# A change to a kernel

A Trainium2 kernel in raw Bass. Each change is traced through the code before it is run; then its result is given, and at the end why.

## The inputs

From the reference program:

~~~python
D_MODEL = 1024
BATCH = 1
SEQ = 1024
DEPTH = 2
N_MIXERS = 4
BLOCK = 128
CONV_K = 4
ROPE_THETA = 10000.0
EPS = 1e-6
LN_EPS = 1e-5
DEEPNORM_ALPHA = (2 * DEPTH) ** 0.25
DEEPNORM_BETA = (8 * DEPTH) ** -0.25
GDN_HEADS = 8
GDN_DK = 128
GDN_DV = 128
GDN_CHUNK = 64
GDN_QK = GDN_HEADS * GDN_DK
GDN_V = GDN_HEADS * GDN_DV
GDN_CONV = 2 * GDN_QK + GDN_V
GDN_IN = GDN_CONV + GDN_V + 2 * GDN_HEADS
SWA_HEADS = 16
SWA_KV_HEADS = 2
SWA_HD = 64
SWA_WINDOW = 128
SWA_Q = SWA_HEADS * SWA_HD
SWA_KV = SWA_KV_HEADS * SWA_HD
SWA_IN = SWA_Q + 2 * SWA_KV + SWA_Q
FOX_HEADS = 16
FOX_HD = 64
FOX_W = FOX_HEADS * FOX_HD
FOX_IN = 4 * FOX_W + FOX_HEADS
MLSTM_HEADS = 8
MLSTM_DQK = 64
MLSTM_DV = 128
MLSTM_CHUNK = 64
MLSTM_QKW = MLSTM_HEADS * MLSTM_DQK
MLSTM_V = MLSTM_HEADS * MLSTM_DV
MLSTM_IN = 2 * MLSTM_QKW + 3 * MLSTM_V + 2 * MLSTM_HEADS
kernel_name = "hybrid_interleaved_gdn_swa_fox_mlstm"
~~~

The reference program's inputs, by name, type and shape:

~~~text
x: float32 [1, 1024, 1024]
a_w_in: float32 [1, 1024, 4112]
a_conv: float32 [1, 4, 3072]
a_a_log: float32 [1, 8]
a_dt_bias: float32 [1, 8]
a_norm_g: float32 [1, 128]
a_w_out: float32 [1, 1024, 1024]
b_w_in: float32 [1, 1024, 2304]
b_sinks: float32 [1, 16]
b_w_out: float32 [1, 1024, 1024]
c_w_in: float32 [0, 1024, 4112]
c_f_bias: float32 [0, 16]
c_q_norm: float32 [0, 64]
c_k_norm: float32 [0, 64]
c_w_out: float32 [0, 1024, 1024]
d_w_in: float32 [0, 1024, 4112]
d_conv: float32 [0, 4, 1024]
d_gate_bias: float32 [0, 16]
d_norm_g: float32 [0, 128]
d_w_out: float32 [0, 1024, 1024]
ln_g: float32 [2, 1024]
ln_b: float32 [2, 1024]
~~~

## The kernel

This version passes the check below. Parts that the changes do not touch are left out, as marked.

~~~python
from contextlib import ExitStack
import numpy as np
import concourse.bass as bass
from concourse import mybir
F32 = mybir.dt.float32
F32R = mybir.dt.float32r
ALU = mybir.AluOpType
ACT = mybir.ActivationFunctionType
P = 128
SEQ = 1024
DM = 1024
NT = SEQ // P
NK = DM // P
HALF = 512
ALPHA = float(4 ** 0.25)
EPS = 1e-6
LN_EPS = 1e-5
NEG = -1e30
GH = 8
CONV_K = 4
QKV_TILES = 3 * GH
TILES = QKV_TILES + GH
GDN_IN = 4112
GATE_COL = 128 * TILES
QKV_GROUPS = 2 * QKV_TILES
SH = 16
HD = 64
KVH = 2
SWA_Z0 = 1280
SCALE = HD ** -0.5
UNITS = SH // 4 * NT
WR = 10
SLICES = 3 * NK
PASSES = 3
GROUP = NK * PASSES
STEP = 6
AT_OUT = (0.11, 0.12, 0.14)
AT_TOKEN, AT_TOKEN_STEP = (0.16, 0.22), 0.014
AT_MATRIX, AT_MATRIX_STEP = 0.28, 0.018
AT_INVERSE, AT_INVERSE_STEP = 0.45, 0.02
AT_SCAN, AT_SCAN_STEP = 0.55, 0.023
LAST_INVERSE, LAST_SCAN, LAST_SCAN_STEP = 0.18, 0.28, 0.028
def plan(p):
    if p < GH:
        groups = list(range(6 * p, 6 * p + 6))
    elif p < GH + 2:
        groups = list(range(QKV_GROUPS + GH * (p - GH), QKV_GROUPS + GH * (p - GH + 1)))
    else:
        groups = []
    last = 2 * TILES - 2
    events = []
    for i, g in enumerate(groups):
        t0 = GROUP * i
        for q in range(0, GROUP, STEP):
            events.append((t0 + q, 0, ("mm", g, q)))
        end = t0 + GROUP - 0.5
        events.append((end, 1, ("end", g, 0)))
        if g % 2 == 0 and g // 2 + 1 < TILES:
            events.append((t0 + 4, 1, ("weights", g // 2 + 1, 0)))
            if g // 2 + 2 < TILES:
                events.append((t0 + 16, 1, ("fetch", g // 2 + 2, 0)))
        if g % 2 == 0 and g // 2 + 1 < TILES:
            events.append((t0 + 9, 1, ("low", g // 2 + 1, 0)))
        for k in range(5 if g < QKV_GROUPS else 2):
            if g < last:
                events.append((end + 0.2 + k * 4.2, 2, ("piece", g, k)))
            elif k == 0:
                events.append((end + 0.2, 2, ("piece", g, k)))
    span = GROUP * max(len(groups), 1)
    slots = []
    if 0 <= p - 3 < GH:
        slots += [(AT_OUT[0], ("OF", 0)), (AT_OUT[1], ("OS", 0)), (AT_OUT[2], ("OT", 0))]
    if 0 <= p - 1 < GH:
        for i in range(2):
            slots += [(AT_TOKEN[i], ("T", i))]
            slots += [(AT_TOKEN[i] + AT_TOKEN_STEP * (q + 0.5), ("TA", 4 * i + q)) for q in range(4)]
        slots += [(AT_MATRIX + AT_MATRIX_STEP * c, ("M", c)) for c in range(NT + 1)]
    for r in (p - 3, p - 2):
        if 0 <= r < GH:
            inverse, scan, step = (AT_INVERSE, AT_SCAN, AT_SCAN_STEP) if r < GH - 1 else \
                                  (LAST_INVERSE, LAST_SCAN, LAST_SCAN_STEP)
            items = [(inverse + AT_INVERSE_STEP * i, ("L", i - 1) if i else ("X", 0)) for i in range(5)]
            items += [(scan + step * (3 * c + i), ("ABC"[i], c)) for c in range(NT) for i in range(3)]
            shift = p - 2 - r
            slots += [(at - shift, (n, c, r)) for at, (n, c) in items if 0 <= at - shift < 1]
    for at, item in slots:
        events.append((at * span, 3, (item + (0,))[:3]))
    events.sort(key=lambda e: (e[0], e[1]))
    out = [e[2] for e in events]
    if p == GH + 2:
        out += [("piece", last, 1), ("piece", last + 1, 1)]
    return out
PLANS = [plan(p) for p in range(GH + 3)]
class Link:
    def __init__(self, eng, sem):
        self.eng, self.sem, self.n = eng, sem, 0
    def next(self, ins):
        ins.then_inc(self.sem, 1)
        self.n += 1
    def wait(self):
        self.eng.wait_ge(self.sem, self.n)
def hybrid_trunk(nc, x, a_w_in, a_conv, a_a_log, a_dt_bias, a_norm_g, a_w_out, b_w_in, b_sinks, b_w_out,
# ... lines 103 to 106 left out
    blocks_in = nc.dram_tensor("blocks_in", [2, NT * 4, 32, 32], F32).ap()
    blocks_out = nc.dram_tensor("blocks_out", [2, NT * 4, 32, 32], F32).ap()
    ctx = ExitStack()
    with ctx:
        def sem(name):
            return ctx.enter_context(nc.semaphore(name))
        def sbuf(stack, name, shape, dt=F32):
            return stack.enter_context(nc.sbuf_tensor(name, shape, dt))
        ps = ctx.enter_context(nc.psum_tensor("ps", [P, 8, HALF], F32))
# ... lines 116 to 122 left out
        vT = sbuf(st, "vT", [P, SEQ])
        k_dec = [sbuf(st, f"k_dec{i}", [P, NT, P]) for i in range(2)]
        v_tok = [sbuf(st, f"v_tok{i}", [P, NT, P]) for i in range(2)]
        aT = [sbuf(st, f"aT{i}", [P, NT, P]) for i in range(2)]
        nT = [sbuf(st, f"nT{i}", [P, NT, P]) for i in range(2)]
# ... lines 128 to 142 left out
        decay = [sbuf(st, f"decay{i}", [P, P]) for i in range(2)]
        blocks = sbuf(st, "blocks", [32, 32, 32])
        rank1 = sbuf(st, "rank1", [32, 256])
        tri = sbuf(st, "tri", [P, P])
        causal = sbuf(st, "causal", [P, P])
        sc = {n: sbuf(st, "sc_" + n, [P, GH, NT]) for n in
              ("beta", "g", "gc", "exp", "nexp", "kdec", "elast", "ssk", "ssq", "cj", "ncj", "rk", "aq", "sso")}
        bias2 = sbuf(st, "bias2", [P, 2, GH])
        convw = sbuf(st, "convw", [P, CONV_K, QKV_TILES])
        norm_g = sbuf(st, "norm_g", [P, 1])
        sq_junk = sbuf(st, "sq_junk", [P, 2, P])
        sso_junk = sbuf(st, "sso_junk", [P, 2, P])
        gates = vT[0:16, :]
        conv_rows = qT[0][0:CONV_K, :]
        gt = conv[:, :].rearrange("p (a h c) -> p a h c", a=8, h=GH)
        st.close()
        st = ExitStack()
# ... lines 160 to 208 left out
        s_wlo = sem("s_wlo")
        s_group = sem("s_group")
        s_gev = sem("s_gev")
        s_gtr = sem("s_gtr")
        s_gd = sem("s_gd")
        s_ga = sem("s_ga")
        s_gc = sem("s_gc")
        s_halo = sem("s_halo")
        s_evac = sem("s_evac")
        s_tap = sem("s_tap")
        s_th = sem("s_th")
        s_silu = sem("s_silu")
        s_zth = sem("s_zth")
        s_zt = sem("s_zt")
        s_gated = sem("s_gated")
        s_dve = sem("s_dve")
        s_act = sem("s_act")
        s_tr = sem("s_tr")
        s_sq = sem("s_sq")
        s_tev = sem("s_tev")
        s_ak = sem("s_ak")
        s_rk = sem("s_rk")
        s_vs = sem("s_vs")
        s_gcr = sem("s_gcr")
        s_dp = sem("s_dp")
        s_dt = sem("s_dt")
        s_kk = sem("s_kk")
        s_m = sem("s_m")
        s_pin = sem("s_pin")
        s_pb = sem("s_pb")
        s_pool = sem("s_pool")
        s_inv = sem("s_inv")
        s_pout = sem("s_pout")
        s_xt = sem("s_xt")
        s_xr = sem("s_xr")
# ... lines 244 to 252 left out
        s_su = sem("s_su")
        s_av = sem("s_av")
        s_state = sem("s_state")
        s_o = sem("s_o")
        s_sso = sem("s_sso")
        s_of = sem("s_of")
        s_fs = sem("s_fs")
        s_oscaled = sem("s_oscaled")
        s_ot = sem("s_ot")
        s_otev = sem("s_otev")
        s_out = sem("s_out")
        L = []
# ... lines 265 to 301 left out
        def bank_free(eng, g):
            if g < 0:
                eng.wait_ge(s_gev, g + 3)
            elif g < QKV_GROUPS:
                eng.wait_ge(s_evac, g + 1)
            else:
                eng.wait_ge(s_zt, g - QKV_GROUPS + 1)
        def channel_tile(w):
            return (w % 3) * GH + w // 3 if w < QKV_TILES else w
        @block.sync
        def _(sp):
# ... lines 313 to 319 left out
            for h in range(GH):
# ... lines 321 to 324 left out
                sp.wait_ge(s_pin, 64 * (h + 1))
                sp.dma_start(blocks[:, :, :], blocks_in[h % 2]).then_inc(s_pb, 16)
                sp.wait_ge(s_inv, h + 1)
                sp.dma_start(blocks_out[h % 2], blocks[:, :, :]).then_inc(s_pout, 16)
                sp.wait_ge(s_pout, 16 * (h + 1))
                if h:
# ... lines 331 to 336 left out
            def out_stage(i):
                s = L[i]
                if i == 0:
                    sp.wait_ge(s_gated, 2 * GH)
                else:
                    sp.wait_ge(s_bg, NK)
# ... lines 343 to 382 left out
        def _(pool):
# ... lines 384 to 399 left out
            for h in range(GH):
                pool.wait_ge(s_pb, 16 * (h + 1))
                for m in range(30, 0, -1):
# ... lines 403 to 408 left out
                    inner.wait()
                flat = blocks[:, :, :].rearrange("p a b -> p (a b)")
                pool.memset(flat[:, 0:1024:33], 1.0).then_inc(s_inv, 1)
            if stop == 0:
# ... lines 413 to 427 left out
        def _(pe):
# ... lines 429 to 446 left out
            def project(g, q):
                w, b = g // 2, g % 2
                if q == 0:
                    pe.wait_ge(s_whi, w + 2)
                    pe.wait_ge(s_wlo, w + 2)
                    if g >= 0:
                        bank_free(pe, g - 2)
                for i in range(q, q + STEP):
                    k, j = i // PASSES, i % PASSES
                    lhs = (w_hi, w_hi, w_lo)[j][w % 2]
                    rhs = (act_hi, act_lo, act_hi)[j]
                    mm = pe.matmul(ps[:, g % 2, :], lhs[:, k, :], rhs[:, k, HALF * b:HALF * (b + 1)],
                                   start=(i == 0), stop=(i == GROUP - 1))
                if q + STEP == GROUP:
                    mm.then_inc(s_group, 1)
            for g in (-2, -1):
                for q in range(0, GROUP, STEP):
                    project(g, q)
            pe.wait_ge(s_gev, 2)
# ... lines 466 to 468 left out
            pe.wait_ge(s_gd, 3)
            g_all = sc["g"][:, :, :].rearrange("p h c -> p (h c)")
            pe.matmul(ps[:, 3, 128:192], tri[:, :], g_all, start=True, stop=True)
            pe.matmul(ps[:, 3, 192:256], tri[:, P - 1:P].broadcast_to([P, P]), g_all,
                      start=True, stop=True).then_inc(s_gc, 1)
            def token_major(h, i):
                if i == 0:
                    pe.wait_ge(s_silu, 6 * (h + 1))
                    if h >= 1:
                        pe.wait_ge(s_m, NT * h)
                    if h >= 2:
                        pe.wait_ge(s_xl, 2 * (h - 1))
                        pe.wait_ge(s_otev, 2 * (h - 1))
                if 2 * h + i > 0:
                    pe.wait_ge(s_tev, 2 * h + i)
                for bank, src in ((6, qT[h % 3]), (7, kT[h % 3]), (5, vT)):
                    for c in range(4):
                        mm = pe.transpose(ps[:, bank, c * P:(c + 1) * P],
                                          src[:, (4 * i + c) * P:(4 * i + c + 1) * P], ident[:, :])
                mm.then_inc(s_tr, 1)
            def scores(h, c):
                if c == 0:
                    pe.wait_ge(s_tev, 2 * h + 2)
                else:
                    pe.wait_ge(s_dp, NT * h + c)
                pe.matmul(ps[:, 7, 0:P], sc["g"][:, h, c:c + 1].broadcast_to([P, P]), tri[:, :],
                          start=True, stop=True).then_inc(s_gcr, 1)
                if c >= 2:
                    pe.wait_ge(s_m, NT * h + c - 1)
                bank = 5 + c % 2
                cut = slice(c * P, (c + 1) * P)
                pe.matmul(ps[:, bank, 0:P], kT[h % 3][:, cut], kT[h % 3][:, cut], start=True, stop=True)
                pe.matmul(ps[:, bank, P:2 * P], kT[h % 3][:, cut], qT[h % 3][:, cut],
                          start=True, stop=True).then_inc(s_kk, 1)
            def level(h, i):
                n = nT[h % 2]
                if i == 0:
                    pe.wait_ge(s_xr, h + 1)
                    pe.wait_ge(s_m, NT * min(h + 2, GH))
                    if h >= 1:
                        pe.wait_ge(s_otev, 2 * h)
# ... lines 510 to 535 left out
            def with_state(h, c):
                if c == 0:
                    return
                cut = slice(c * P, (c + 1) * P)
                pe.wait_ge(s_state, 7 * h + c)
                pe.wait_ge(s_o, NT * h + c)
                pe.matmul(ps[:, 2, 0:P], kT[h % 3][:, cut], state[:, :], start=True, stop=True).then_inc(s_ks, 1)
                if 7 * h + c - 1 > 0:
                    pe.wait_ge(s_oq, 7 * h + c - 1)
                pe.matmul(ps[:, 3, 0:P], qT[h % 3][:, cut], state[:, :], start=True, stop=True).then_inc(s_qs, 1)
            def solve(h, c):
                if c == 0:
                    pe.wait_ge(s_xl, 2 * h + 2)
                    pe.wait_ge(s_vs, h + 1)
                    rhs = v_tok[h % 2][:, 0, :]
                else:
                    pe.wait_ge(s_resid, 7 * h + c)
                    rhs = resid[:, :]
                if 7 * h + c > 0:
                    pe.wait_ge(s_oq, 7 * h + c)
                pe.matmul(ps[:, 3, P:2 * P], xT[:, c, :], rhs, start=True, stop=True).then_inc(s_y, 1)
            def update(h, c):
                pe.wait_ge(s_vnew, NT * h + c + 1)
                if c == 0 and h >= 1:
                    pe.wait_ge(s_o, NT * h)
                if c < NT - 1:
                    pe.matmul(ps[:, 4, 0:P], k_dec[h % 2][:, c, :], v_new[:, :], start=True, stop=True)\
                      .then_inc(s_su, 1)
                pe.matmul(ps[:, 2, P:2 * P], aT[h % 2][:, c, :], v_new[:, :], start=True, stop=True)\
                  .then_inc(s_av, 1)
            def transpose_out(h):
                pe.wait_ge(s_oscaled, h + 1)
                pe.wait_ge(s_m, NT * min(h + 2, GH))
                for b in range(2):
                    for c in range(4):
                        mm = pe.transpose(ps[:, 5 + b, c * P:(c + 1) * P], o_tok[:, 4 * b + c, :], ident[:, :])
                    mm.then_inc(s_ot, 1)
# ... lines 573 to 592 left out
                def turn(t):
                    pe.wait_ge(s["ln"], t + 1)
                    for b in range(2):
                        n = 2 * t + b
                        if n >= 4:
                            pe.wait_ge(s["xlo"], n - 3)
                        for k in range(4):
                            mm = pe.transpose(ps[:, 4 + n % 4, k * P:(k + 1) * P],
                                              tok[:, t, (4 * b + k) * P:(4 * b + k + 1) * P], ident[:, :])
                        mm.then_inc(s["xtr"], 1)
# ... lines 603 to 641 left out
            def turn_tokens(n):
                pe.wait_ge(q_rope, n + 1)
                if n >= 2:
                    pe.wait_ge(q_tev, n - 1)
                for c in range(2 if n < NT else 4):
                    mm = pe.transpose(ps[:, 2 + n % 2, c * P:(c + 1) * P], qr[:, n % 2, c * P:(c + 1) * P], ident[:, :])
                mm.then_inc(q_tr, 1)
# ... lines 649 to 655 left out
            def logits(u):
                jj, n = u // NT, u % NT
                if u >= 1:
                    pe.wait_ge(s_logit, u)
                for i in range(4):
                    r = 64 * (i % 2)
                    mm = pe.matmul(ps[:, 2 + i % 2, 256 * (i // 2):256 * (i // 2 + 1)],
                                   bT[r:r + 64, 2 * jj + i // 2, n * P:(n + 1) * P],
                                   kd[r:r + 64, jj // 2, n * P:(n + 2) * P], start=True, stop=True)
                mm.then_inc(s_s, 1)
# ... lines 666 to 680 left out
            def turn_probs(u):
                pe.wait_ge(s_norm, u + 1)
                for w, done in ((0, s_pe0), (1, s_pe1)):
                    if u >= 1:
                        pe.wait_ge(done, u)
                    for i in range(4):
                        mm = pe.transpose(ps[:, 4 + w, i * P:(i + 1) * P], logit[:, u % 2, i, w * P:(w + 1) * P],
                                          ident[:, :])
                    mm.then_inc(s_pt, 1)
# ... lines 690 to 712 left out
        def _(act):
            own = Link(act, s_act)
            def fetch(w):
                if w >= 0:
                    act.wait_ge(s_wlo, w + 1)
                if w < 0:
                    act.dma_start(w_raw[:, :, 0:16], wa_tiles[:, :, GATE_COL:GDN_IN]).then_inc(s_wraw, 16)
                else:
                    c0 = P * channel_tile(w)
                    act.dma_start(w_raw[:, :, :], wa_tiles[:, :, c0:c0 + P]).then_inc(s_wraw, 16)
            def high(w):
                act.wait_ge(s_wraw, 16 * (w + 2))
                if w >= 1:
                    act.wait_ge(s_group, 2 * w)
                act.activation(w_hi[w % 2][:, :, :], w_raw[:, :, :], ACT.Copy).then_inc(s_whi, 1)
            fetch(-1)
            act.wait_ge(s_const, 5)
            high(-1)
            for n in range(2 * NT):
                act.wait_ge(s_xtr, n + 1)
                t, b = n // 2, n % 2
                act.activation(act_hi[:, 4 * b:4 * b + 4, t * P:(t + 1) * P],
                               ps[:, 4 + n % 4, :].rearrange("p (k q) -> p k q", k=4), ACT.Copy).then_inc(s_xhi, 1)
                if n == 1:
                    fetch(0)
            high(0)
            fetch(1)
            for b in range(2):
                act.wait_ge(s_group, b + 1)
                act.activation(gates[:, HALF * b:HALF * (b + 1)], ps[0:16, b, :], ACT.Copy).then_inc(s_gev, 1)
            act.wait_ge(s_gd, 1)
            act.activation(gt[:, 4], gt[:, 0], ACT.Exp).then_inc(s_ga, 1)
# ... lines 745 to 750 left out
            act.activation(sc["exp"][:, :, :], sc["gc"][:, :, :], ACT.Exp).then_inc(s_ga, 1)
            act.activation(sc["kdec"][:, :, :], gt[:, 1], ACT.Exp).then_inc(s_ga, 1)
            act.activation(sc["elast"][:, :, :], gt[:, 0], ACT.Exp).then_inc(s_ga, 1)
            def evacuate(g):
                b = g % 2
                act.wait_ge(s_group, g + 3)
                if g >= QKV_GROUPS:
                    if g == QKV_GROUPS:
                        act.wait_ge(s_silu, QKV_GROUPS)
                    else:
                        act.wait_ge(s_zt, g - QKV_GROUPS)
                    act.activation(th[:, :], ps[:, b, :], ACT.Tanh, scale=0.5).then_inc(s_zth, 1)
                    return
                if g >= 2:
                    act.wait_ge(s_tap, g - 1)
                    act.wait_ge(s_halo, g // 2)
                if b:
                    act.wait_ge(s_evac, g)
                    act.activation(xs[:, 1, 0:CONV_K - 1], xs[:, 0, HALF:HALF + CONV_K - 1], ACT.Copy)\
                       .then_inc(s_halo, 1)
                act.activation(xs[:, b, CONV_K - 1:], ps[:, b, :], ACT.Copy).then_inc(s_evac, 1)
            def gate_tanh(g):
                act.wait_ge(s_tap, g + 1)
                if g:
                    act.wait_ge(s_silu, g)
                act.activation(th[:, :], conv[:, :], ACT.Tanh).then_inc(s_th, 1)
            def token_major(h, c):
                i, q = c // 4, c % 4
                if q == 0:
                    act.wait_ge(s_tr, 2 * h + i + 1)
                    if h >= 2:
                        act.wait_ge(s_av, NT * (h - 1))
                kc = ps[:, 7, q * P:(q + 1) * P]
                n = 2 * (NT * h + c)
                if n >= 2:
                    act.wait_ge(s_sq, n - 1)
                act.activation(sq_junk[:, 0, :], ps[:, 6, q * P:(q + 1) * P], ACT.Square,
                               accum_out=sc["ssq"][:, h, c:c + 1]).then_inc(s_sq, 1)
                if n >= 2:
                    act.wait_ge(s_sq, n)
                act.activation(sq_junk[:, 1, :], kc, ACT.Square, accum_out=sc["ssk"][:, h, c:c + 1])\
                   .then_inc(s_sq, 1)
                act.activation(k_dec[h % 2][:, c, :], kc, ACT.Copy, scale=sc["kdec"][:, h, c:c + 1])
                if q == 3:
                    act.activation(v_tok[h % 2][:, 4 * i:4 * i + 4, :],
                                   ps[:, 5, :].rearrange("p (c q) -> p c q", c=4), ACT.Copy).then_inc(s_tev, 1)
            def squares(h, c):
                act.wait_ge(s_o, NT * h + c + 1)
                if NT * h + c >= 2:
                    act.wait_ge(s_sso, NT * h + c - 1)
                act.activation(sso_junk[:, c % 2, :], o_tok[:, c, :], ACT.Square, accum_out=sc["sso"][:, h, c:c + 1])\
                   .then_inc(s_sso, 1)
            for p, events in enumerate(PLANS):
                h, o = p - 1, p - 3
                for kind, a, b in events:
                    r = b
                    if kind == "end":
                        evacuate(a)
                    elif kind == "piece" and a < QKV_GROUPS and b == 3:
                        gate_tanh(a)
                    elif kind == "weights":
                        high(a)
                    elif kind == "fetch":
                        fetch(a)
                    elif kind == "TA":
                        token_major(h, a)
                    elif kind == "OF":
                        act.wait_ge(s_of, o + 1)
                        act.activation(sc["sso"][:, o, :], sc["sso"][:, o, :], ACT.Sqrt).then_inc(s_fs, 1)
                    elif kind == "OT":
                        for q in range(2):
                            act.wait_ge(s_ot, 2 * o + q + 1)
                            act.activation(tok[:, o, HALF * q:HALF * (q + 1)], ps[:, 5 + q, :], ACT.Copy)\
                               .then_inc(s_otev, 1)
                    elif kind == "M":
                        if a == 1:
                            act.wait_ge(s_ak, h + 1)
                            act.activation(sc["rk"][:, h, :], sc["rk"][:, h, :], ACT.Sqrt).then_inc(s_rk, 1)
                        if a < NT:
                            act.wait_ge(s_dp, NT * h + a + 1)
                            act.activation(decay[a % 2][:, :], decay[a % 2][:, :], ACT.Exp).then_inc(s_dt, 1)
                    elif kind == "L" and a == 0:
                        act.wait_ge(s_lv, 4 * r + 1)
                        src = ps[:, 6, 0:256].rearrange("p (c j) -> p c j", c=NT)
                        act.activation(uT[32:64, :, 0:32], src[32:64], ACT.Copy)
                        act.activation(uT[96:128, :, 0:32], src[96:128], ACT.Copy).then_inc(s_ut, 1)
                    elif kind == "L" and a == 2:
                        act.wait_ge(s_lv, 4 * r + 3)
                        act.activation(uT[64:128, :, :], ps[64:128, 6, :].rearrange("p (c j) -> p c j", c=NT),
                                       ACT.Copy).then_inc(s_ut, 1)
                    elif kind == "A" and a >= 1:
                        act.wait_ge(s_qs, 7 * r + a)
                        act.activation(q_state[:, :], ps[:, 3, 0:P], ACT.Copy, scale=sc["exp"][:, r, a:a + 1])\
                           .then_inc(s_oq, 1)
                        squares(r, a - 1)
                    elif kind == "B":
                        act.wait_ge(s_y, NT * r + a + 1)
                        act.activation(v_new[:, :], ps[:, 3, P:2 * P], ACT.Copy, scale=sc["cj"][:, r, a:a + 1])\
                           .then_inc(s_vnew, 1)
                    elif kind == "C" and a == NT - 1:
                        squares(r, a)
            def out_stage(i):
# ... lines 853 to 858 left out
                for k in range(NK):
                    if i == 0:
                        act.wait_ge(s_gated, 2 * (k + 1))
                    else:
                        act.wait_ge(s_bg, k + 1)
                    act.activation(act_hi[:, k, :], src[:, k, :], ACT.Copy).then_inc(s["ohi"], 1)
                    if k == 0:
                        act.wait_ge((s_gated, s_bg)[i], (2 * GH, NK)[i])
                    act.wait_ge(s["wr"][k % 2], 16 * (k // 2 + 1))
                    act.activation(wo_hi[:, k, :], wo_raw[:, k % 2, :], ACT.Copy).then_inc(s["wohi"], 1)
                def high_x(t):
                    for b in range(2):
                        n = 2 * t + b
                        act.wait_ge(s["xtr"], n + 1)
                        act.activation(act_hi[:, 4 * b:4 * b + 4, t * P:(t + 1) * P],
                                       ps[:, 4 + n % 4, :].rearrange("p (k q) -> p k q", k=4), ACT.Copy)\
                           .then_inc(s["xhi"], 1)
                for t in range(NT):
                    act.wait_ge(s["st"], t + 1)
                    act.activation(mv[:, t % 2, 3:4], mv[:, t % 2, 2:3], ACT.Sqrt).then_inc(s["sqrt"], 1)
                    if i == 0 and t >= 1:
                        high_x(t - 1)
# ... lines 881 to 886 left out
            def high_slice(n):
                w = 256 if n < NK else HALF
                act.wait_ge(q_raw[n % 2], 16 * (n // 2 + 1))
                if n >= WR:
                    act.wait_ge(q_group, NT * ((n - WR) // NK + 1))
                act.activation(ws_hi[:, n % WR, 0:w], ws_raw[:, n % 2, 0:w], ACT.Copy).then_inc(q_hi, 1)
            for n in range(WR):
                high_slice(n)
# ... lines 895 to 908 left out
            def high_gate(j):
                act.wait_ge(z_rawd, 16 * (j + 1))
                if j >= 2:
                    act.wait_ge(z_group, 2 * (j - 1))
                act.activation(z_hi[j % 2][:, :, :], z_raw[:, :, :], ACT.Copy).then_inc(z_his, 1)
            high_gate(0)
            for u in range(UNITS + 2):
# ... lines 916 to 928 left out
                if u < UNITS and u % 2:
                    g = u // 2
                    act.wait_ge(z_group, g + 1)
                    if g:
                        act.wait_ge(z_t, g)
                    act.activation(zt[:, :], ps[:, g % 2, :], ACT.Tanh, scale=0.5).then_inc(z_th, 1)
                if u % 4 == 1 and u // 4 + 1 < NK:
                    high_gate(u // 4 + 1)
            out_stage(1)
        @block.vector
        def _(dve):
            own = Link(dve, s_dve)
            def low(w):
                dve.wait_ge(s_whi, w + 2)
                dve.tensor_tensor(w_lo[w % 2][:, :, :], w_raw[:, :, :], w_hi[w % 2][:, :, :].bitcast(F32),
                                  ALU.subtract).then_inc(s_wlo, 1)
# ... lines 945 to 958 left out
            own.next(dve.tensor_tensor(gt[:, 1], lg[:, GH:2 * GH, :],
                                       bias2[:, 0, :].unsqueeze(2).broadcast_to([P, GH, NT]), ALU.add))
            dve.tensor_scalar(gt[:, 0], lg[:, 0:GH, :], -1.0, 80.0, ALU.mult, ALU.min).then_inc(s_gd, 1)
            own.wait()
            own.next(dve.tensor_scalar(gt[:, 2], gt[:, 1], -1.0, None, ALU.mult))
            own.wait()
            dve.tensor_tensor(gt[:, 3], gt[:, 1], gt[:, 2], ALU.min).then_inc(s_gd, 1)
            dve.wait_ge(s_ga, 3)
            own.next(dve.scalar_tensor_tensor(gt[:, 2], gt[:, 1], 0.0, gt[:, 6], ALU.max, ALU.add))
            own.next(dve.tensor_scalar(gt[:, 7], gt[:, 4], 1.0, None, ALU.add))
            own.wait()
            dve.scalar_tensor_tensor(sc["g"][:, :, :], gt[:, 2], -1.0,
                                     bias2[:, 1, :].unsqueeze(2).broadcast_to([P, GH, NT]), ALU.mult, ALU.mult)\
               .then_inc(s_gd, 1)
            own.next(dve.reciprocal(sc["beta"][:, :, :], gt[:, 7]))
            dve.wait_ge(s_gc, 1)
            gcp = ps[:, 3, 128:192].rearrange("p (h c) -> p h c", h=GH)
            glp = ps[:, 3, 192:256].rearrange("p (h c) -> p h c", h=GH)
            dve.tensor_copy(sc["gc"][:, :, :], gcp).then_inc(s_gd, 1)
            dve.tensor_copy(gt[:, 0], glp).then_inc(s_gd, 1)
# ... lines 979 to 983 left out
            def piece(g, k):
                w, b = g // 2, g % 2
                if g >= QKV_GROUPS:
                    zacc = xs[:, b, CONV_K - 1:]
                    z = g - QKV_GROUPS
                    if k == 0:
                        dve.wait_ge(s_zth, z + 1)
                        dve.wait_ge(s_tap, QKV_GROUPS)
                        if z >= 2:
                            dve.wait_ge(s_gated, z - 1)
                        dve.scalar_tensor_tensor(zacc, th[:, :], 1.0, ps[:, b, :], ALU.add, ALU.mult).then_inc(s_zt, 1)
                    else:
                        dve.wait_ge(s_zt, z + 1)
# ... lines 997 to 1010 left out
                elif k < CONV_K:
                    own.wait()
                    ins = dve.scalar_tensor_tensor(conv[:, :], xs[:, b, k:k + HALF], convw[:, k, tile:tile + 1], conv[:, :],
                                                   ALU.mult, ALU.add)
                    if k == CONV_K - 1:
                        ins.then_inc(s_tap, 1)
                    else:
                        own.next(ins)
                else:
                    dve.wait_ge(s_th, g + 1)
                    kind = w % 3
                    if kind == 2:
                        if h >= 1:
                            dve.wait_ge(s_tr, 2 * h)
                        dst = vT
                    else:
                        if h >= 3:
                            dve.wait_ge(s_y, NT * (h - 2))
                        dst = (qT, kT)[kind][h % 3]
                    dve.scalar_tensor_tensor(dst[:, HALF * b:HALF * (b + 1)], th[:, :], 1.0, conv[:, :],
                                             ALU.add, ALU.mult).then_inc(s_silu, 1)
            def scalars(h):
                dve.wait_ge(s_tev, 2 * h + 2)
                dve.tensor_scalar(sc["rk"][:, h, :], sc["ssk"][:, h, :], EPS, None, ALU.add).then_inc(s_ak, 1)
                dve.wait_ge(s_ak, h + 1)
                own.next(dve.tensor_scalar(sc["ssk"][:, h, :], sc["ssk"][:, h, :], EPS, None, ALU.add))
                own.wait()
                own.next(dve.reciprocal(sc["ssk"][:, h, :], sc["ssk"][:, h, :]))
                own.next(dve.tensor_scalar(sc["aq"][:, h, :], sc["ssq"][:, h, :], EPS, P * EPS, ALU.add, ALU.mult))
                own.wait()
                own.next(dve.tensor_tensor(sc["cj"][:, h, :], sc["ssk"][:, h, :], sc["beta"][:, h, :], ALU.mult))
                own.wait()
                own.next(dve.tensor_scalar(sc["ncj"][:, h, :], sc["cj"][:, h, :], -1.0, None, ALU.mult))
            def exponents(h, c):
                dve.wait_ge(s_gcr, NT * h + c + 1)
                if NT * h + c >= 2:
                    dve.wait_ge(s_m, NT * h + c - 1)
                dve.scalar_tensor_tensor(decay[c % 2][:, :], ps[:, 7, 0:P], sc["gc"][:, h, c:c + 1], causal[:, :],
                                         ALU.subtract, ALU.min).then_inc(s_dp, 1)
            def matrices(h, c):
                dve.wait_ge(s_dt, NT * h + c + 1)
                dve.wait_ge(s_kk, NT * h + c + 1)
                bank = 5 + c % 2
                if c == 0:
                    own.wait()
                own.next(dve.scalar_tensor_tensor(nT[h % 2][:, c, :], ps[:, bank, 0:P], sc["ncj"][:, h, c:c + 1],
                                                  decay[c % 2][:, :], ALU.mult, ALU.mult))
                dve.tensor_tensor(aT[h % 2][:, c, :], ps[:, bank, P:2 * P], decay[c % 2][:, :], ALU.mult)\
                   .then_inc(s_m, 1)
            for p, events in enumerate(PLANS):
                h, o = p - 1, p - 3
                for kind, a, b in events:
                    r = b
                    if kind == "piece":
                        piece(a, b)
                    elif kind == "low":
                        low(a)
                    elif kind == "OF":
                        dve.wait_ge(s_sso, NT * (o + 1))
                        dve.scalar_tensor_tensor(sc["sso"][:, o, :], sc["sso"][:, o, :], 1.0 / P, sc["aq"][:, o, :],
                                                 ALU.mult, ALU.add).then_inc(s_of, 1)
                    elif kind == "OS":
                        dve.wait_ge(s_fs, o + 1)
                        own.next(dve.reciprocal(sc["aq"][:, o, :], sc["sso"][:, o, :]))
                        own.wait()
                        dve.tensor_tensor(o_tok[:, :, :], o_tok[:, :, :],
                                          sc["aq"][:, o, :].unsqueeze(2).broadcast_to([P, NT, P]), ALU.mult)\
                           .then_inc(s_oscaled, 1)
                    elif kind == "M":
                        if a == 0:
                            scalars(h)
                        if a < NT:
                            exponents(h, a)
                        if a >= 1:
                            matrices(h, a - 1)
                        if a == NT:
                            dve.wait_ge(s_rk, h + 1)
                            dve.tensor_tensor(v_tok[h % 2][:, :, :], v_tok[h % 2][:, :, :],
                                              sc["rk"][:, h, :].unsqueeze(2).broadcast_to([P, NT, P]), ALU.mult)\
                               .then_inc(s_vs, 1)
                    elif kind == "X":
                        dve.wait_ge(s_xt, 64 * (r + 1))
                        if r >= 1:
                            dve.wait_ge(s_ot, 2 * r)
                        dve.memset(xr[0:32, :, 32:64], 0.0)
                        dve.transpose(xr[0:32, :, 0:32], xT[0:32, :, 0:32])
                        dve.transpose(xr[32:64, :, 32:64], xT[32:64, :, 32:64])
                        dve.transpose(xr[64:96, :, 0:32], xT[64:96, :, 64:96]).then_inc(s_xr, 1)
                    elif kind == "L" and a == 1:
                        dve.wait_ge(s_lv, 4 * r + 2)
                        src = ps[:, 7, 0:256].rearrange("p (c j) -> p c j", c=NT)
                        dve.tensor_copy(xT[0:32, :, 32:64], src[0:32])
                        dve.tensor_copy(xT[64:96, :, 96:128], src[64:96])
                        dve.tensor_copy(xr[32:64, :, 0:32], src[32:64]).then_inc(s_xl, 1)
                    elif kind == "L" and a == 3:
# ... lines 1106 to 1108 left out
                    elif kind == "A" and a >= 1:
                        dve.wait_ge(s_ks, 7 * r + a)
                        if a == 1:
                            dve.wait_ge(s_vs, r + 1)
                        dve.scalar_tensor_tensor(resid[:, :], ps[:, 2, 0:P], sc["nexp"][:, r, a:a + 1],
                                                 v_tok[r % 2][:, a, :], ALU.mult, ALU.add).then_inc(s_resid, 1)
                    elif kind == "C":
                        if a < NT - 1:
# ... lines 1117 to 1119 left out
                            else:
                                dve.wait_ge(s_state, 7 * r + a)
                                dve.scalar_tensor_tensor(state[:, :], state[:, :], sc["elast"][:, r, a:a + 1],
                                                         ps[:, 4, 0:P], ALU.mult, ALU.add).then_inc(s_state, 1)
                        dve.wait_ge(s_av, NT * r + a + 1)
                        if a == 0:
                            dve.tensor_copy(o_tok[:, 0, :], ps[:, 2, P:2 * P]).then_inc(s_o, 1)
                        else:
                            dve.wait_ge(s_oq, 7 * r + a)
                            dve.tensor_tensor(o_tok[:, a, :], ps[:, 2, P:2 * P], q_state[:, :], ALU.add)\
                               .then_inc(s_o, 1)
            def out_stage(i):
# ... lines 1132 to 1141 left out
                def low_x(t):
                    for b in range(2):
                        n = 2 * t + b
                        dve.wait_ge(s["xhi"], n + 1)
                        cut = (slice(None), slice(4 * b, 4 * b + 4), slice(t * P, (t + 1) * P))
                        dve.tensor_tensor(act_lo[cut], ps[:, 4 + n % 4, :].rearrange("p (k q) -> p k q", k=4),
                                          act_hi[cut].bitcast(F32), ALU.subtract).then_inc(s["xlo"], 1)
                dve.wait_ge(s["params"], 32)
                for t in range(NT):
# ... lines 1151 to 1159 left out
                    for half in range(2):
                        cut = slice(HALF * half, HALF * (half + 1))
                        dve.scalar_tensor_tensor(yr[:, q, cut], x_old[:, cut], ALPHA, ps[:, 2 * q + half, :],
                                                 ALU.mult, ALU.add).then_inc(s["yev"], 1)
                    for half in range(2):
                        dve.wait_ge(s["yev"], 2 * t + half + 1)
# ... lines 1166 to 1168 left out
                    own.wait()
                    dve.tensor_scalar(mv[:, q, 2:3], mv[:, q, 1:2], LN_EPS, None, ALU.add).then_inc(s["st"], 1)
                    dve.wait_ge(s["sqrt"], t + 1)
                    own.next(dve.reciprocal(mv[:, q, 3:4], mv[:, q, 3:4]))
# ... lines 1173 to 1178 left out
                    dst = tok[:, t, :] if i == 0 else yr[:, q, :]
                    dve.tensor_tensor(dst, yr[:, q, :], lnb[:, :], ALU.add).then_inc(s["ln"], 1)
                    if i == 0 and t >= 1:
                        low_x(t - 1)
# ... lines 1183 to 1188 left out
            def low_slice(n):
                w = 256 if n < NK else HALF
                dve.wait_ge(q_hi, n + 1)
                dve.tensor_tensor(ws_lo[:, n % WR, 0:w], ws_raw[:, n % 2, 0:w], ws_hi[:, n % WR, 0:w].bitcast(F32),
                                  ALU.subtract).then_inc(q_lo, 1)
# ... lines 1194 to 1196 left out
            for n in range(3 * NT):
# ... lines 1198 to 1220 left out
                if bl == 0:
                    dst = qr[:, n % 2, 0:2 * w].rearrange("p (h e d) -> p h e d", h=KVH, e=2)
                    own.next(dve.tensor_tensor(dst[:, :, 0, :], a, b, ALU.add))
                    dve.tensor_tensor(dst[:, :, 1, :], a, b, ALU.add).then_inc(q_rope, 1)
                else:
                    dve.tensor_tensor(qr[:, n % 2, :].rearrange("p (h d) -> p h d", h=heads), a, b, ALU.add)\
                       .then_inc(q_rope, 1)
            def low_gate(j):
                dve.wait_ge(z_his, j + 1)
                dve.tensor_tensor(z_lo[j % 2][:, :, :], z_raw[:, :, :], z_hi[j % 2][:, :, :].bitcast(F32),
                                  ALU.subtract).then_inc(z_los, 1)
            low_gate(0)
            dve.wait_ge(q_c, 6)
            for u in range(UNITS + 2):
# ... lines 1235 to 1290 left out
                if u < UNITS and u % 2:
# ... lines 1292 to 1296 left out
                    dve.scalar_tensor_tensor(zg[:, j % 2, HALF * b:HALF * (b + 1)], zt[:, :], 1.0, ps[:, g % 2, :],
                                             ALU.add, ALU.mult).then_inc(z_t, 1)
                if u % 4 == 1 and u // 4 + 1 < NK:
                    low_gate(u // 4 + 1)
            out_stage(1)
_INS = ["x", "a_w_in", "a_conv", "a_a_log", "a_dt_bias", "a_norm_g", "a_w_out", "b_w_in", "b_sinks", "b_w_out",
        "ln_g", "ln_b"]
def rope_tables():
    half = HD // 2
    inv = np.float32(10000.0) ** (-np.arange(half, dtype=np.float32) / np.float32(half))
    ang = np.arange(SEQ, dtype=np.float32)[:, None] * inv[None, :]
    cos, sin = np.cos(ang), np.sin(ang)
    return (np.concatenate([cos, cos], axis=1).astype(np.float32),
            np.concatenate([-sin, sin], axis=1).astype(np.float32))
def kernel(**inputs):
# ... lines 1312 to 1317 left out
    for name, a in named:
        arrays[f"in_{name}"] = a
        args.append(nc.dram_tensor(f"in_{name}", a.shape, mybir.dt.from_np(a.dtype), kind="ExternalInput").ap())
    args.append(nc.dram_tensor("out_0", (1, SEQ, DM), F32, kind="ExternalOutput").ap())
# ... lines 1322 to 1325 left out
~~~

## The check

Each version is built for the chip and then run in the instruction-level simulator with its race detector on. The run must end, and the outputs must be finite and agree with the reference within bounds. A version can fail by a data race, a semaphore race, a deadlock, NaN or inf, wrong values, a read of memory that it has not written, or a refusal by the build. The simulator fills memory that was never written with NaN and refuses most reads of bytes that still belong to an earlier tile. The race detector takes semaphore waits and drains, with what follows from them, as order. Queue order serves between TensorE's matmuls and transposes, except in the row-tile case below; on another engine it does not order a compute instruction's write after an earlier compute instruction's read, whatever the distance. It also counts as data races, when nothing orders them, two engines on one PSUM bank and 32-partition quadrant, reads included; two matmuls from different row tiles of one tiling mode into one bank and quadrant; and two Pool instructions in which different Q7 cores both read or both write the same 16 partitions, the cores being counted from each operand's start partition. A wait on an engine's compute instruction covers its earlier compute instructions. Most reads of SBUF or PSUM bytes last written under another tensor's name are refused, padding included.

## Change 1, to the kernel above

~~~diff
--- before.py
+++ after.py
@@ -33,13 +33,13 @@
 SLICES = 3 * NK
 PASSES = 3
 GROUP = NK * PASSES
-STEP = 6
-AT_OUT = (0.11, 0.12, 0.14)
-AT_TOKEN, AT_TOKEN_STEP = (0.16, 0.22), 0.014
-AT_MATRIX, AT_MATRIX_STEP = 0.28, 0.018
-AT_INVERSE, AT_INVERSE_STEP = 0.45, 0.02
-AT_SCAN, AT_SCAN_STEP = 0.55, 0.023
-LAST_INVERSE, LAST_SCAN, LAST_SCAN_STEP = 0.18, 0.28, 0.028
+STEP = 3
+AT_ROOTS, AT_SCALE, AT_OUT = 0.175, 0.185, 0.2
+AT_TOKEN = (0.215, 0.25)
+AT_MATRIX, AT_MATRIX_STEP = 0.29, 0.02
+AT_BLOCKS, AT_INVERSE, AT_INVERSE_STEP = 0.4, 0.465, 0.02
+AT_SCAN, AT_SCAN_STEP = 0.54, 0.026
+LAST_BLOCKS, LAST_INVERSE, LAST_SCAN, LAST_SCAN_STEP = 0.21, 0.23, 0.32, 0.028
 def plan(p):
     if p < GH:
         groups = list(range(6 * p, 6 * p + 6))
@@ -68,18 +68,20 @@
                 events.append((end + 0.2, 2, ("piece", g, k)))
     span = GROUP * max(len(groups), 1)
     slots = []
+    if 0 <= p - 3 < GH or 0 <= p - 2 < GH:
+        slots += [(AT_ROOTS, ("OF", 0))]
     if 0 <= p - 3 < GH:
-        slots += [(AT_OUT[0], ("OF", 0)), (AT_OUT[1], ("OS", 0)), (AT_OUT[2], ("OT", 0))]
+        slots += [(AT_SCALE, ("OS", 0)), (AT_OUT, ("OT", 0))]
+    if 0 <= p - 2 < GH:
+        slots += [(AT_SCALE, ("VS", 0))]
     if 0 <= p - 1 < GH:
-        for i in range(2):
-            slots += [(AT_TOKEN[i], ("T", i))]
-            slots += [(AT_TOKEN[i] + AT_TOKEN_STEP * (q + 0.5), ("TA", 4 * i + q)) for q in range(4)]
+        slots += [(AT_TOKEN[i], ("T", i)) for i in range(2)]
         slots += [(AT_MATRIX + AT_MATRIX_STEP * c, ("M", c)) for c in range(NT + 1)]
     for r in (p - 3, p - 2):
         if 0 <= r < GH:
-            inverse, scan, step = (AT_INVERSE, AT_SCAN, AT_SCAN_STEP) if r < GH - 1 else \
-                                  (LAST_INVERSE, LAST_SCAN, LAST_SCAN_STEP)
-            items = [(inverse + AT_INVERSE_STEP * i, ("L", i - 1) if i else ("X", 0)) for i in range(5)]
+            blocks, inverse, scan, step = (AT_BLOCKS, AT_INVERSE, AT_SCAN, AT_SCAN_STEP) if r < GH - 1 else \
+                                          (LAST_BLOCKS, LAST_INVERSE, LAST_SCAN, LAST_SCAN_STEP)
+            items = [(blocks, ("X", 0))] + [(inverse + AT_INVERSE_STEP * i, ("L", i)) for i in range(4)]
             items += [(scan + step * (3 * c + i), ("ABC"[i], c)) for c in range(NT) for i in range(3)]
             shift = p - 2 - r
             slots += [(at - shift, (n, c, r)) for at, (n, c) in items if 0 <= at - shift < 1]
@@ -221,6 +223,7 @@
         s_zth = sem("s_zth")
         s_zt = sem("s_zt")
         s_gated = sem("s_gated")
+        s_kd = sem("s_kd")
         s_dve = sem("s_dve")
         s_act = sem("s_act")
         s_tr = sem("s_tr")
@@ -481,6 +484,7 @@
                         pe.wait_ge(s_otev, 2 * (h - 1))
                 if 2 * h + i > 0:
                     pe.wait_ge(s_tev, 2 * h + i)
+                    pe.wait_ge(s_kd, 2 * h + i)
                 for bank, src in ((6, qT[h % 3]), (7, kT[h % 3]), (5, vT)):
                     for c in range(4):
                         mm = pe.transpose(ps[:, bank, c * P:(c + 1) * P],
@@ -489,6 +493,7 @@
             def scores(h, c):
                 if c == 0:
                     pe.wait_ge(s_tev, 2 * h + 2)
+                    pe.wait_ge(s_kd, 2 * h + 2)
                 else:
                     pe.wait_ge(s_dp, NT * h + c)
                 pe.matmul(ps[:, 7, 0:P], sc["g"][:, h, c:c + 1].broadcast_to([P, P]), tri[:, :],
@@ -774,26 +779,23 @@
                 if g:
                     act.wait_ge(s_silu, g)
                 act.activation(th[:, :], conv[:, :], ACT.Tanh).then_inc(s_th, 1)
-            def token_major(h, c):
-                i, q = c // 4, c % 4
-                if q == 0:
-                    act.wait_ge(s_tr, 2 * h + i + 1)
-                    if h >= 2:
-                        act.wait_ge(s_av, NT * (h - 1))
-                kc = ps[:, 7, q * P:(q + 1) * P]
-                n = 2 * (NT * h + c)
-                if n >= 2:
-                    act.wait_ge(s_sq, n - 1)
-                act.activation(sq_junk[:, 0, :], ps[:, 6, q * P:(q + 1) * P], ACT.Square,
-                               accum_out=sc["ssq"][:, h, c:c + 1]).then_inc(s_sq, 1)
-                if n >= 2:
-                    act.wait_ge(s_sq, n)
-                act.activation(sq_junk[:, 1, :], kc, ACT.Square, accum_out=sc["ssk"][:, h, c:c + 1])\
-                   .then_inc(s_sq, 1)
-                act.activation(k_dec[h % 2][:, c, :], kc, ACT.Copy, scale=sc["kdec"][:, h, c:c + 1])
-                if q == 3:
-                    act.activation(v_tok[h % 2][:, 4 * i:4 * i + 4, :],
-                                   ps[:, 5, :].rearrange("p (c q) -> p c q", c=4), ACT.Copy).then_inc(s_tev, 1)
+            def token_major(h, i):
+                act.wait_ge(s_tr, 2 * h + i + 1)
+                if h >= 2:
+                    act.wait_ge(s_av, NT * (h - 1))
+                for q in range(4):
+                    c = 4 * i + q
+                    n = 2 * (NT * h + c)
+                    if n >= 2:
+                        act.wait_ge(s_sq, n - 1)
+                    act.activation(sq_junk[:, 0, :], ps[:, 6, q * P:(q + 1) * P], ACT.Square,
+                                   accum_out=sc["ssq"][:, h, c:c + 1]).then_inc(s_sq, 1)
+                    if n >= 2:
+                        act.wait_ge(s_sq, n)
+                    act.activation(sq_junk[:, 1, :], ps[:, 7, q * P:(q + 1) * P], ACT.Square,
+                                   accum_out=sc["ssk"][:, h, c:c + 1]).then_inc(s_sq, 1)
+                act.activation(v_tok[h % 2][:, 4 * i:4 * i + 4, :],
+                               ps[:, 5, :].rearrange("p (c q) -> p c q", c=4), ACT.Copy).then_inc(s_tev, 1)
             def squares(h, c):
                 act.wait_ge(s_o, NT * h + c + 1)
                 if NT * h + c >= 2:
@@ -812,20 +814,21 @@
                         high(a)
                     elif kind == "fetch":
                         fetch(a)
-                    elif kind == "TA":
+                    elif kind == "T":
                         token_major(h, a)
                     elif kind == "OF":
-                        act.wait_ge(s_of, o + 1)
-                        act.activation(sc["sso"][:, o, :], sc["sso"][:, o, :], ACT.Sqrt).then_inc(s_fs, 1)
+                        if o >= 0:
+                            act.wait_ge(s_of, o + 1)
+                            act.activation(sc["sso"][:, o, :], sc["sso"][:, o, :], ACT.Sqrt).then_inc(s_fs, 1)
+                        if o + 1 < GH:
+                            act.wait_ge(s_ak, o + 2)
+                            act.activation(sc["rk"][:, o + 1, :], sc["rk"][:, o + 1, :], ACT.Sqrt).then_inc(s_rk, 1)
                     elif kind == "OT":
                         for q in range(2):
                             act.wait_ge(s_ot, 2 * o + q + 1)
                             act.activation(tok[:, o, HALF * q:HALF * (q + 1)], ps[:, 5 + q, :], ACT.Copy)\
                                .then_inc(s_otev, 1)
                     elif kind == "M":
-                        if a == 1:
-                            act.wait_ge(s_ak, h + 1)
-                            act.activation(sc["rk"][:, h, :], sc["rk"][:, h, :], ACT.Sqrt).then_inc(s_rk, 1)
                         if a < NT:
                             act.wait_ge(s_dp, NT * h + a + 1)
                             act.activation(decay[a % 2][:, :], decay[a % 2][:, :], ACT.Exp).then_inc(s_dt, 1)
@@ -1066,9 +1069,24 @@
                     elif kind == "low":
                         low(a)
                     elif kind == "OF":
-                        dve.wait_ge(s_sso, NT * (o + 1))
-                        dve.scalar_tensor_tensor(sc["sso"][:, o, :], sc["sso"][:, o, :], 1.0 / P, sc["aq"][:, o, :],
-                                                 ALU.mult, ALU.add).then_inc(s_of, 1)
+                        if o >= 0:
+                            dve.wait_ge(s_sso, NT * (o + 1))
+                            dve.scalar_tensor_tensor(sc["sso"][:, o, :], sc["sso"][:, o, :], 1.0 / P,
+                                                     sc["aq"][:, o, :], ALU.mult, ALU.add).then_inc(s_of, 1)
+                    elif kind == "T":
+                        dve.wait_ge(s_tr, 2 * h + a + 1)
+                        if h >= 2:
+                            dve.wait_ge(s_av, NT * (h - 1))
+                        dve.tensor_tensor(k_dec[h % 2][:, 4 * a:4 * a + 4, :],
+                                          ps[:, 7, :].rearrange("p (c q) -> p c q", c=4),
+                                          sc["kdec"][:, h, 4 * a:4 * a + 4].unsqueeze(2).broadcast_to([P, 4, P]),
+                                          ALU.mult).then_inc(s_kd, 1)
+                    elif kind == "VS":
+                        v = p - 2
+                        dve.wait_ge(s_rk, v + 1)
+                        dve.tensor_tensor(v_tok[v % 2][:, :, :], v_tok[v % 2][:, :, :],
+                                          sc["rk"][:, v, :].unsqueeze(2).broadcast_to([P, NT, P]), ALU.mult)\
+                           .then_inc(s_vs, 1)
                     elif kind == "OS":
                         dve.wait_ge(s_fs, o + 1)
                         own.next(dve.reciprocal(sc["aq"][:, o, :], sc["sso"][:, o, :]))
@@ -1083,11 +1101,6 @@
                             exponents(h, a)
                         if a >= 1:
                             matrices(h, a - 1)
-                        if a == NT:
-                            dve.wait_ge(s_rk, h + 1)
-                            dve.tensor_tensor(v_tok[h % 2][:, :, :], v_tok[h % 2][:, :, :],
-                                              sc["rk"][:, h, :].unsqueeze(2).broadcast_to([P, NT, P]), ALU.mult)\
-                               .then_inc(s_vs, 1)
                     elif kind == "X":
                         dve.wait_ge(s_xt, 64 * (r + 1))
                         if r >= 1:
~~~

### Trace

1. Hunks in order.
- Constants: `STEP` 6→3; `AT_*` slots moved. `TA` is gone; `VS` is new.
- `plan`: `OF` is issued for p-3 or p-2 in range; `OS`, `OT`, `VS`, `T`, `X`, `L` are re-slotted.
- New semaphore `s_kd`.
- PE `token_major` and `scores`: new waits on `s_kd`, before writes of banks 5, 6, 7.
- ACT `token_major(h, i)`: whole half per call, banks 6, 7, 5; the `k_dec` write is removed.
- ACT `OF`: guarded, and takes the `rk` square root out of `M`.
- DVE `OF` guarded; new DVE `T` (reads bank 7, writes `k_dec`); new `VS` (scales `v_tok`, raises `s_vs`); the same scaling is removed from `M` at a == NT.

2. `STEP = 3`. `range(0, 24, 3)` gives q = 0, 3, ..., 21; `if q + STEP == GROUP` is met at 21, so `s_group` still rises once per group. The last "mm" event is at t0+21, before "end" at t0+23.5. PASSES is 3, so i runs 0..23 with `start` at 0 and `stop` at 23. Closed.

3. Does slot order create a wait cycle? For p = 5: h = 4, o = 2, r = 3 is new and r = 2 is finishing. The scan of r = 2 ends at 0.54 + 0.026*23 = 1.138, that is 0.138 of p = 5. `OF` at 0.175 waits `s_sso` NT*3, which that scan completes. `OS` and `VS` are at 0.185, `OT` at 0.2, `T` at 0.215. ACT's `T` waits `s_av` NT*3 = 24, heads 0..2, done at 0.138. PE's `T` waits `s_otev` 2*3, raised at `OT`. Matrices run 0.29..0.45; level 0 at 0.465 waits `s_m` NT*min(5, 8) = 40, heads 0..4, raised by 0.45. All needed work is earlier in the lists.

4. Ends of that schedule. At p = 2, o = -1: `if o >= 0` skips the sum part and ACT does `rk` for head 0 after `s_ak` ≥ 1, raised by `scalars(0)` in p = 1. At p = 10, o + 1 = 8 fails `o + 1 < GH`, and no `VS` is issued. At p = 9, r = 7: `X` at 0.21 waits `s_ot` 14, issued by PE at `OT` 0.2; levels begin at 0.23, scan at 0.32, after `VS` at 0.185. The printed waits form no cycle. Body lines of `level` are partly left out.

5. Does `VS` read `v_tok` before it is whole? DVE `dve.wait_ge(s_rk, v + 1)`; ACT raises `s_rk` after both `v_tok` copies for head v on its own queue (p - 1), and DVE had also waited `s_tev` 2v+2 in `scalars`. The scaled `v_tok` reaches PE through `s_vs` in `solve` and DVE through `dve.wait_ge(s_vs, r + 1)` in `A`. ACT's overwrite of that slot two heads later waits `s_av` NT*(h-1). Closed by those lines.

6. Is `rk` safe? `scalars` writes it with `s_ak`; ACT waits `s_ak` o+2 and roots head o+1 in place; DVE reads it after `s_rk`. Per head there is one increment of each. Closed.

7. Is `sc["kdec"]` ordered for the new DVE read? ACT writes it with `s_ga` before the plan loop. By `T` of head 0, DVE has passed `dve.wait_ge(s_th, g + 1)` in `piece`, raised by a later ACT Tanh; a wait on an engine's compute instruction covers its earlier compute instructions. Shapes: [P, 4, P] output, bank 7 as [P, 4, P], [P, 4] broadcast to [P, 4, P]. One PSUM input, SBUF output: legal for VectorE.

8. Who reads the new `k_dec`? PE `update`. PE passed `pe.wait_ge(s_kd, 2 * h + 2)` in `scores(h, 0)` long before. The overwrite two heads on is held by DVE's `dve.wait_ge(s_av, NT * (h - 1))`; the last `update` matmul of head h-2 raises `s_av` after all of that head's `s_su` matmuls. Closed.

9. Now PSUM bank 7 during `T`. PE fills it with `src` kT and raises `s_tr`. ACT: `act.wait_ge(s_tr, 2 * h + i + 1)`, then for q = 0..3 a Square of bank 6 and `act.activation(sq_junk[:, 1, :], ps[:, 7, q * P:(q + 1) * P], ACT.Square, ...)`. DVE: `dve.wait_ge(s_tr, 2 * h + a + 1)`, then one `tensor_tensor` over all of `ps[:, 7, :]`. Is there any wait between the two? For h = 0, a = 0 both engines wait `s_tr` ≥ 1. ACT's inner waits are on `s_sq`, its own. DVE's only other wait is `s_av`, skipped for h < 2, and from h = 2 on it concerns an earlier head. `s_kd` is awaited by PE only; `s_tev` is awaited by DVE only in `scalars`, at `M` 0, after `T`. So neither bank 7 read is ordered with the other.

10. Does that count when both only read? Both cover all 128 partitions, hence the same bank in all four quadrants. The Trainium skill's page "PSUM — Partial Sum Buffer" states that ScalarE and VectorE reading the same bank and quadrant at once raises a collision, reads against reads included, with wrong data for the readers. The check counts two engines on one bank and quadrant, reads included. The old code had ACT alone read bank 7 here: Square and the `k_dec` Copy were on one queue.

11. Could the plan separate them in practice? Both items sit in the same slot, 0.215 or 0.25, and both engines are released by the same `s_tr` increment. DVE's 512-element read runs while ACT does its Squares; even if timing were to part them, no semaphore does. The conflict recurs at both halves of every head.

12. Other places: PE's next overwrite of banks 5 to 7 waits both `s_tev` and `s_kd`, so PE against the readers is ordered. `v_tok` Copy reads bank 5 by ACT only, and DVE does not read bank 6 in this slot.

13. Ranking: the unordered ACT and DVE reads of bank 7 are the one fault found, present on every schedule from head 0, before any output could be compared. Deadlock and stale data found no support. The forecast is a data race by PSUM bank conflict.

Verdict before the run: it fails with a data race (chance of passing: 4 in 100).

### Result

The version failed with a data race.

~~~text
PsumBankConflict: PSUM bank conflict (core 0): Activation READ(ps) and the earlier DVE READ(ps) both use PSUM bank 7, partitions 0-31, and nothing orders them: the earlier instruction is DVE instruction #69 and engine Activation is only synchronized with DVE instructions through #66.
Prior Instruction I-10172 : DVE TensorTensor wait:S[s_tr]>=1 out=[dt.float32@k_dec0_set:[[1024, 128], [1, 512]]] in=[dt.float32@ps_set+3584:[[4096, 128], [1, 512]], dt.float32@sc_kdec_set:[[64, 128], [1, 4], [0, 128]]] op=AluOpType.mult  update:S[s_kd]++1
Current Instruction I-7959 : ACT Activation out=[dt.float32@sq_junk_set+128:[[256, 128], [1, 128]], dt.float32@sc_ssk_set:[[64, 128], [1, 1]]] in=[dt.float32@ps_set+3584:[[4096, 128], [1, 128]], 0, 1, 0] func=ActivationFunctionType.Square  update:S[s_sq]++1
~~~

## Trying a fix

Step 9 found it: DVE I-10172 reads bank 7 after only `s_tr` ≥ 1, and Activation I-7959 squares bank 7, synchronized only through DVE #66, not #69. The repair must make DVE's `T` wait for that half's Squares; `s_sq` counts them without waiting for the bank 5 copy.

~~~diff
--- before.py
+++ after.py
@@ -1076,4 +1076,5 @@
                     elif kind == "T":
                         dve.wait_ge(s_tr, 2 * h + a + 1)
+                        dve.wait_ge(s_sq, 2 * (NT * h + 4 * a + 4))
                         if h >= 2:
                             dve.wait_ge(s_av, NT * (h - 1))
~~~

Each half adds eight `s_sq` increments, so the wait asks for 8, 16, 24 and so on, exactly the Squares through that half. DVE then reads bank 7 after ACT's last read, and ACT's next one follows PE's wait on `s_kd`. No ACT work before those Squares needs this or a later DVE item, so no cycle appears. What remains is a fault in the moved slots or left-out lines that the first message hid. Chance of passing: 86 in 100.

The patched version passed the check.

The pass confirms that one wait on `s_sq` orders the two readers, with the change's slot plan and its move of `k_dec` to DVE kept; the patched version was not run on a chip. The patch cures the fault and gives up the overlap of DVE's product with that half's Squares; DVE's later work also waits behind it. "The repair must make DVE's `T` wait" is too strong: ACT's bank 7 Squares waiting on `s_kd` would also order the pair.

## Why change 1 failed

Two engines may use one PSUM bank and quadrant only if semaphore waits or drains, or what follows from them, order the two accesses, reads included. The check states this, and the Trainium skill's PSUM page agrees: ScalarE and VectorE reading one bank and quadrant together raise an error and mostly return wrong data. Before the change, Square and the `k_dec` Copy shared ACT's queue. A chip would meet the collision wherever the reads overlap in time (not run).

The trace in hindsight. Steps 9 and 10 decided it, and both hold: step 9 found that no wait parts the two readers, and step 10 supplied the rule.

The deadlock check of steps 3 and 4 rested partly on left-out lines of `level`, as step 4 said. The patched version keeps the slot plan and passed, which speaks against a deadlock in it.

To carry over. When a read of a PSUM bank moves from one engine to another, check that it is ordered against every access to the same bank and quadrant left on the first engine; that both engines wait for the same producer does not order them with each other.
